# A change to a kernel

A Trainium2 kernel in Tile. Each change is traced through the code before it is run; then its result is given, and at the end why.

## The inputs

From the reference program:

~~~python
D_MODEL = 2048
BATCH = 1
SEQ = 512
DEPTH = 1
HEAD_DIM = 128
D_MIX = D_MODEL
FOX_HEADS = 8
NSA_HEADS = 8
NSA_KV_HEADS = 2
NSA_GROUP = NSA_HEADS // NSA_KV_HEADS
CMP_LEN = 32
CMP_STRIDE = 16
CMP_HIDDEN = 2 * HEAD_DIM
SLC_LEN = 64
SLC_TOPK = 16
WINDOW = 512
Q_BLOCK = 128
D_FF = ((8 * D_MODEL // 3 + 255) // 256) * 256
ROPE_THETA = 10000.0
NORM_EPS = 1e-6
MASK_VALUE = -1e30
SEL_BONUS = 1e6
D_IN = (3 * FOX_HEADS * HEAD_DIM + FOX_HEADS + NSA_HEADS * HEAD_DIM
        + 6 * NSA_KV_HEADS * HEAD_DIM + 3 * NSA_HEADS)
kernel_name = "hymba_fox_nsa_adaln_block"
_drawn_inputs = setup_inputs
def setup_inputs(seed: int = 0) -> dict:
    key = jax.random.key(seed)
    ks = jax.random.split(key, 24)
    f32 = jnp.float32
    nrm = lambda k, shape, s: jax.random.normal(k, shape, f32) * s
    L = DEPTH
    x = jax.random.normal(ks[0], (BATCH, SEQ, D_MODEL), f32)
    c = jax.random.normal(ks[1], (BATCH, D_MODEL), f32)
    offset = jax.random.randint(ks[2], (BATCH, 1), 0, 1024, dtype=jnp.int32)
    positions = offset + jnp.arange(SEQ, dtype=jnp.int32)[None, :]
    return {
        "x": x,
        "c": c,
        "positions": positions,
        "w_ada": nrm(ks[3], (L, D_MODEL, 6 * D_MODEL), 0.5 * D_MODEL ** -0.5),
        "b_ada": nrm(ks[4], (L, 6 * D_MODEL), 0.02),
        "norm_attn": 1.0 + nrm(ks[5], (L, D_MODEL), 0.02),
        "norm_ffn": 1.0 + nrm(ks[6], (L, D_MODEL), 0.02),
        "w_in": nrm(ks[7], (L, D_MODEL, D_IN), D_MODEL ** -0.5),
        "b_fgate": 2.0 + nrm(ks[8], (L, FOX_HEADS), 0.5),
        "cmp_pos": nrm(ks[9], (L, CMP_LEN, HEAD_DIM), 0.02),
        "w_kc1": nrm(ks[10], (L, CMP_LEN * HEAD_DIM, CMP_HIDDEN), (CMP_LEN * HEAD_DIM) ** -0.5),
        "w_kc2": nrm(ks[11], (L, CMP_HIDDEN, HEAD_DIM), CMP_HIDDEN ** -0.5),
        "w_vc1": nrm(ks[12], (L, CMP_LEN * HEAD_DIM, CMP_HIDDEN), (CMP_LEN * HEAD_DIM) ** -0.5),
        "w_vc2": nrm(ks[13], (L, CMP_HIDDEN, HEAD_DIM), CMP_HIDDEN ** -0.5),
        "beta_fox": 1.0 + nrm(ks[14], (L, FOX_HEADS * HEAD_DIM), 0.02),
        "beta_nsa": 1.0 + nrm(ks[15], (L, NSA_HEADS * HEAD_DIM), 0.02),
        "w_out": nrm(ks[16], (L, D_MIX, D_MODEL), D_MIX ** -0.5),
        "w_gate": nrm(ks[17], (L, D_MODEL, D_FF), D_MODEL ** -0.5),
        "w_up": nrm(ks[18], (L, D_MODEL, D_FF), D_MODEL ** -0.5),
        "w_down": nrm(ks[19], (L, D_FF, D_MODEL), D_FF ** -0.5),
        "final_norm": 1.0 + nrm(ks[20], (D_MODEL,), 0.02),
    }
def setup_inputs(seed=0):
    import zlib
    import numpy as np
    out = dict(_drawn_inputs(seed))
    spreads = {}
    factors = {'norm_attn': 8.0,
     'norm_ffn': 8.0,
     'cmp_pos': 8.0,
     'beta_fox': 8.0,
     'beta_nsa': 8.0,
     'final_norm': 2.878}
    for name, (base, spread) in spreads.items():
        noise = np.random.default_rng([zlib.crc32(name.encode()), seed]).standard_normal(out[name].shape)
        drawn = base * np.exp(spread * noise) if base else spread * noise
        out[name] = __import__('jax').numpy.asarray(drawn.astype(out[name].dtype))
    for name, factor in factors.items():
        out[name] = (out[name] * factor).astype(out[name].dtype)
    return out
~~~

## The kernel

This version passes the check below. Parts that the changes do not touch are left out, as marked.

~~~python
from contextlib import ExitStack
import numpy as np
import concourse.bass as bass
import concourse.tile as tile
from concourse import mybir
from concourse._compat import with_exitstack
F32 = mybir.dt.float32
F32R = mybir.dt.float32r
I32 = mybir.dt.int32
AF = mybir.ActivationFunctionType
OP = mybir.AluOpType
AX = mybir.AxisListType
P = 128
T = 512
NT = T // P
D = 2048
ND = D // P
DFF = 5632
HD = 128
FH = 8
NH = 8
EPS = 1e-6
ADW = 8
LAG = 2
LAGS = (3, 4, 5), (2, 3, 4)
R_C, R_D, R_F, R_V = 1.0, 1.2, 1.0, 0.6
SCALE = HD ** -0.5
NCMP = 31
C_QF, C_KF, C_VF, C_FL = 0, 1024, 2048, 3072
C_QN, C_KC, C_VC = 3080, 4104, 4360
C_KS, C_VS, C_KW, C_VW, C_GN = 4616, 4872, 5128, 5384, 5640
D_IN = 5664
MAGIC = 12582912.0
TWO_PI = 6.283185307179586
PI_C = 3.1415925
GC = 0.7978845608028654
K_ID, K_FRQ, K_NEG, K_ONE = 0, 128, 129, 257
K_TRI, K_CM, K_CN = 258, 770, 898
K_ALL = 1026
def _constants():
# ... lines 41 to 51 left out
    b = np.arange(32)[None, None, :]
    ok = (16 * b + 31 <= q) & (b < NCMP)
    c[:, K_CM:K_CM + P] = ok.reshape(P, P)
    c[:, K_CN:K_CN + P] = np.where(ok, np.float32(0), np.float32(-1e30)).reshape(P, P)
    return c
def _pi_parts():
    out, rest = [], TWO_PI
    for _ in range(3):
        e = 2.0 ** (np.floor(np.log2(rest)) - 7)
        v = np.floor(rest / e) * e
        out.append(float(v))
        rest -= v
    out.append(float(np.float32(rest)))
    return out
@with_exitstack
def hymba_block(ctx: ExitStack, tc: tile.TileContext, x, c, positions, w_ada, b_ada, norm_attn,
# ... lines 68 to 74 left out
    def pool(stack, name, bufs=1, **kw):
        return stack.enter_context(tc.tile_pool(name=name, bufs=bufs, **kw))
    con = pool(ctx, "con")
    act = pool(ctx, "act")
    wts = pool(ctx, "wts")
    ps = pool(ctx, "ps", space=bass.MemoryType.PSUM)
    dram = pool(ctx, "dram", space=bass.MemoryType.DRAM)
    n_uid = [0]
    def uid(s):
        n_uid[0] += 1
        return f"{s}_{n_uid[0]}"
    SETS = {"mm": 4, "s": 3, "o": 1}
    BANKS_A = ["mm"] * 4
    BANKS_B = ["s", "s", "s", "o"]
    ctx.enter_context(tc.manual_schedule(engines={mybir.EngineType.SP}))
    def bank(tag, shape=(P, T)):
        return ps.tile(list(shape), F32, tag=tag, name=uid("ps" + tag), bufs=SETS[tag])
    def split_ap(t):
        return t.bitcast(F32)
    cs = con.tile([P, K_TRI], F32, name="cs")
    nc.sync.dma_start(cs, cst[:, 0:K_TRI])
    ident = cs[:, K_ID:K_ID + P]
    one_col = cs[:, K_ONE:K_ONE + 1]
    ident_r = con.tile([P, P], F32R, name="ident_r")
    mneg_r = con.tile([P, P], F32R, name="mneg_r")
    md = ExitStack()
    mid = pool(md, "mid")
    st = ExitStack()
    early = pool(st, "early")
    st.enter_context(tc.manual_schedule())
    crow = early.tile([ND, P], F32, name="crow")
    nc.sync.dma_start(crow, c[0].rearrange("(q p) -> q p", p=P))
    xtok = {}
    for t in range(NT):
        for g in range(2):
            xt = early.tile([P, D // 2], F32, tag="adw", name=uid("xtok"), bufs=ADW)
            nc.sync.dma_start(xt, x[t * P:(t + 1) * P, g * 1024:(g + 1) * 1024])
            xtok[t, g] = xt
    rows1 = early.tile([P, P], F32, name="rows1")
# ... lines 114 to 116 left out
    rows2 = early.tile([64, P], F32, name="rows2")
# ... lines 118 to 121 left out
    posi = early.tile([P, T], I32, name="posi")
    nc.gpsimd.dma_start(posi, positions.to_broadcast([P, T]))
    bfg = con.tile([P, FH], F32, name="bfg")
    nc.gpsimd.dma_start(bfg, b_fgate.to_broadcast([P, FH]))
    sl = con.tile([P, ND], F32, name="sl")
    se = con.tile([P, ND], F32, name="se")
    b = bank("o")
    nc.tensor.transpose(b[:, 0:ND], crow, ident[0:ND, 0:ND])
    crow = b[:, 0:ND]
    nc.scalar.activation(se, crow, AF.Exp, scale=-1.0)
    nc.vector.tensor_scalar(se, se, 1.0, None, op0=OP.add)
    nc.vector.reciprocal(se, se)
    nc.vector.tensor_tensor(sl, crow, se, op=OP.mult)
    def rstd_of(ssum, n, name):
        v = con.tile([P, NT], F32, name=name)
        r = con.tile([P, NT], F32, name=name + "r")
        s = con.tile([P, NT], F32, name=name + "s")
        nc.vector.tensor_scalar(v, ssum, 1.0 / n, EPS, op0=OP.mult, op1=OP.add)
        nc.scalar.activation(s, v, AF.Sqrt)
        nc.vector.tensor_scalar(v, v, -0.5, None, op0=OP.mult)
        nc.vector.reciprocal(r, s)
        nc.vector.tensor_tensor(s, r, r, op=OP.mult)
        nc.vector.tensor_tensor(s, s, v, op=OP.mult)
        nc.vector.scalar_tensor_tensor(r, s, 1.5, r, op0=OP.add, op1=OP.mult)
        return r
    def rows_of(r, tag, s):
        b = bank(tag)
        for t in range(NT):
            nc.tensor.matmul(b[:, t * P:(t + 1) * P], r[:, t:t + 1].to_broadcast([P, P]), ident,
                             start=True, stop=True)
        nc.scalar.copy(s, b)
        return s
    ssq = con.tile([P, NT], F32, name="ssq")
    ssq4 = early.tile([P, NT, 4], F32, name="ssq4")
    xT = early.tile([P, ND, T], F32, name="xT")
    tags = BANKS_A + BANKS_B
    for t in range(NT):
        for g in range(4):
            src = xtok[t, g // 2][:, g % 2 * T:(g % 2 + 1) * T]
            b = bank(tags[(t * 4 + g) % 8], (P, 4, P))
            for i in range(4):
                nc.tensor.transpose(b[:, i, :], src[:, i * P:(i + 1) * P], ident)
            dst = xT[:, 4 * g:4 * g + 4, t * P:(t + 1) * P]
            junk = early.tile([P, T], F32, tag="mt", name=uid("junk"), bufs=2)
# ... lines 166 to 168 left out
            else:
                nc.vector.scalar_tensor_tensor(junk, src, 1.0, src, op0=OP.mult, op1=OP.mult,
                                               accum_out=ssq4[:, t, g:g + 1])
                nc.scalar.copy(dst, b)
    nc.vector.tensor_reduce(ssq, ssq4, axis=AX.X, op=OP.add)
    vec = con.tile([P, P + 64], F32, name="vec")
    b = bank("s")
    nc.tensor.transpose(b[:, 0:P], rows1, ident)
    nc.vector.tensor_copy(vec[:, 0:P], b[:, 0:P])
    b = bank("s")
    nc.tensor.transpose(b[:, 0:64], rows2, ident[0:64, 0:64])
    nc.vector.tensor_copy(vec[:, P:], b[:, 0:64])
    b_mod = vec[:, 0:96]
# ... lines 182 to 185 left out
    rstd1 = rows_of(rstd_of(ssq, D, "rs1"), "mm", early.tile([P, T], F32, name="rstd1"))
    mod = con.tile([P, 96], F32, name="mod")
    spare, n_split = [], [0]
    def load_w(parts, ct, nk=2, extra=None, src=None, width=T, bufs=3):
        halves = fetch_w(parts, ct, nk, extra, src, width, bufs)
        return halves()
    def fetch_w(parts, ct, nk=2, extra=None, src=None, width=T, bufs=3):
        pl = src or wts
        wr = pl.tile([P, nk, width], F32, tag="wr", name=uid("wr"), bufs=bufs)
        w = 0
        for part, n in parts:
            nc.sync.dma_start(wr[:, :, w:w + n], part(ct * nk * P, nk))
            w += n
        def halves(lo=nc.vector):
            n_split[0] += 1
            if spare and n_split[0] % 3 == 0:
                both = spare[0].tile([P, 2, nk, width], F32R, tag="wx", name=uid("wx"), bufs=1)
                wh, wl = both[:, 0], both[:, 1]
            else:
                wh = pl.tile([P, nk, width], F32R, tag="wh", name=uid("wh"), bufs=2)
                wl = pl.tile([P, nk, width], F32R, tag="wl", name=uid("wl"), bufs=2)
            todo = [(slice(0, w), wr[:, :, 0:w])]
            if extra is not None:
                e = extra[:, ct * nk:(ct + 1) * nk, :]
                todo.append((slice(w, w + e.shape[2]), e))
            for s, v in todo:
                nc.scalar.copy(wh[:, :, s], v)
                lo.tensor_tensor(wl[:, :, s], v, split_ap(wh)[:, :, s], op=OP.subtract)
            return wh, wl
        return halves
    def cols(wd, c0, n):
        def f(r0, nk):
            return wd[r0:r0 + nk * P, c0:c0 + n].rearrange("(k p) n -> p k n", p=P)
        return (f, n)
    def cols2(wd, c0, step, cnt, n):
        return [cols(wd, c0 + i * step, n) for i in range(cnt)]
    def mm_ws(dst, wh, wl, k, w0, ah, al, first, last):
        w = slice(w0, w0 + P)
        nc.tensor.matmul(dst, wh[:, k, w], ah, start=first, stop=False)
        nc.tensor.matmul(dst, wh[:, k, w], al, start=False, stop=False)
        nc.tensor.matmul(dst, wl[:, k, w], ah, start=False, stop=last)
    def mm_as(dst, wh, wl, ah, al, first, last, **kw):
        nc.tensor.matmul(dst, ah, wh, start=first, stop=False, **kw)
        nc.tensor.matmul(dst, al, wh, start=False, stop=False, **kw)
        nc.tensor.matmul(dst, ah, wl, start=False, stop=last, **kw)
# ... lines 231 to 246 left out
    def bank_pieces(out):
        kind, w0, n, b = out
        def ws(wh, wl, k, ahl, first, last):
            mm_ws(b, wh, wl, k, w0, *ahl, first, last)
        def tok(t):
            ts = slice(t * P, (t + 1) * P)
            def f(wh, wl, k, ahl, first, last):
                ah, al = ahl[0][:, ts], ahl[1][:, ts]
                if kind == "as":
                    mm_as(b[t][:, 0:n], wh[:, k, w0:w0 + n], wl[:, k, w0:w0 + n], ah, al, first, last)
                else:
                    pick = [v[:, k, 0:3 * P].rearrange("p (a b) -> p a b", b=P)[:, 0::2, :]
                            if kind == "as02" else v[:, k, w0:w0 + n] for v in (wh, wl)]
                    mm_as(b[t // 2][:, t % 2, :], pick[0], pick[1], ah, al,
                          first and t % 2 == 0, last, skip_group_check=True)
            return f
        return [ws] if kind == "ws" else [tok(t) for t in range(NT)]
    class Attention:
        def __init__(self):
            self.queue, self.wait, self.pv, self.credit = [], [], None, 0.0
        def step(self):
            if self.pv is not None:
                self.pv()
                self.pv = None
            if len(self.wait) >= LAG or (self.wait and not self.queue):
                it = self.wait.pop(0)
                it[1]()
                self.pv = it[2]
            if self.queue:
                it = self.queue.pop(0)
                it[0]()
                self.wait.append(it)
        def busy(self):
            return bool(self.queue or self.wait or self.pv)
        def run(self, n):
            self.credit += n
            while self.credit >= 1:
                self.credit -= 1
                if self.busy():
                    self.step()
        def drain(self):
            while self.busy():
                self.step()
    att = Attention()
    side_ada, side_cmp = [], []
    def pump(side, n):
        while n and side:
            try:
                next(side[0])
                n -= 1
            except StopIteration:
                side.pop(0)
    def ada_block(pl, sec, j, width, nj, raw, tag, bufs, pe=False):
        acc = pl.tile([P, width], F32, tag="acc", name=uid("acc"), bufs=2048 // (4 * width))
        c0 = sec * D + j * width
        src = w_ada[:, c0:c0 + width].rearrange("(q p) n -> p q n", p=P)
        n = width // P
        b = bank("mm") if pe else None
        fresh, opened = True, False
        for q0 in range(0, ND, nj):
            wr = raw.tile([P, nj, width], F32, tag=tag, name=uid("ad"), bufs=bufs)
            nc.sync.dma_start(wr, src[:, q0:q0 + nj, :])
            for q in range(nj):
                s = sl[:, q0 + q:q0 + q + 1]
                if pe and q % 2:
                    for i in range(n):
                        nc.tensor.matmul(b[:, i:i + 1], wr[:, q, i * P:(i + 1) * P], s,
                                         start=not opened, stop=False, skip_group_check=True)
                        opened = True
                elif fresh:
                    nc.vector.tensor_scalar(acc, wr[:, q, :], s, None, op0=OP.mult)
                    fresh = False
                else:
                    nc.vector.scalar_tensor_tensor(acc, wr[:, q, :], s, acc, op0=OP.mult, op1=OP.add)
            yield
        b = b or bank("mm" if pe else "s")
        for i in range(n):
            nc.tensor.matmul(b[:, i:i + 1], acc[:, i * P:(i + 1) * P], one_col, start=not opened, stop=True,
                             skip_group_check=True)
        m0 = sec * ND + j * n
        nc.vector.tensor_tensor(mod[:, m0:m0 + n], b[:, 0:n], b_mod[:, m0:m0 + n], op=OP.add)
    a_vec = con.tile([P, 2, ND], F32, name="a_vec")
    def scale_vec(which, i0, n):
        s0 = (1 if which == 0 else 4) * ND + i0
        nv = n_attn if which == 0 else n_ffn
        nc.vector.scalar_tensor_tensor(a_vec[:, which, i0:i0 + n], mod[:, s0:s0 + n], 1.0,
                                       nv[:, i0:i0 + n], op0=OP.add, op1=OP.mult)
    def act_tile(name, i):
        h = act.tile([P, T], F32R, tag="ah", name=uid(name + "h"), bufs=ND)
        l = act.tile([P, T], F32R, tag="al", name=uid(name + "l"), bufs=ND)
        return h, l
    def modulate(which, i, src, rb, pl):
        return modulate_b(*modulate_a(which, i, src, rb, pl))
    def modulate_a(which, i, src, rb, pl):
        sh = mod[:, (0 if which == 0 else 3) * ND + i:(0 if which == 0 else 3) * ND + i + 1]
        t = pl.tile([P, T], F32, tag="mt", name=uid("mt"), bufs=2)
        nc.vector.scalar_tensor_tensor(t, src, a_vec[:, which, i:i + 1], rb, op0=OP.mult, op1=OP.mult)
        h, l = act_tile("u", i)
        nc.scalar.activation(h, t, AF.Identity, bias=sh)
        return h, l, t, sh
    def modulate_b(h, l, t, sh):
        nc.vector.scalar_tensor_tensor(l, t, sh, split_ap(h), op0=OP.add, op1=OP.subtract)
        return h, l
    cosT = sinT = None
    def tables():
        nonlocal cosT, sinT
        nc.vector.tensor_copy(ident_r, ident)
        yield
        nc.vector.tensor_copy(mneg_r, cs[:, K_NEG:K_NEG + P])
        yield
        cosT = con.tile([P, T], F32, tag="cos", name="cosT")
        sinT = con.tile([P, T], F32, tag="sin", name="sinT")
        ang = posi.bitcast(F32)
        nc.vector.tensor_copy(ang, posi)
        yield
        nc.vector.tensor_scalar(ang, ang, cs[:, K_FRQ:K_FRQ + 1], None, op0=OP.mult)
        yield
        for dst, turn in ((sinT, 0.0), (cosT, 0.25)):
            kk = mid.tile([P, T], F32, tag="wx", name=uid("kk"))
            nc.vector.tensor_scalar(kk, ang, 1.0 / TWO_PI, turn, op0=OP.mult, op1=OP.add)
            yield
            nc.vector.tensor_scalar(kk, kk, MAGIC, None, op0=OP.add)
            yield
            nc.vector.tensor_scalar(kk, kk, MAGIC, None, op0=OP.subtract)
            yield
            cur = ang
            for pc in _pi_parts():
                nc.vector.scalar_tensor_tensor(dst, kk, -pc, cur, op0=OP.mult, op1=OP.add)
                cur = dst
                yield
            if turn:
                nc.vector.tensor_scalar(dst, dst, TWO_PI / 4, None, op0=OP.add)
                yield
            nc.vector.tensor_scalar(dst, dst, PI_C, -PI_C, op0=OP.min, op1=OP.max)
            yield
        for dst in (sinT, cosT):
            nc.scalar.activation(dst, dst, AF.Sin)
    S0 = [bank(t) for t in BANKS_B]
    S1 = [bank("mm") for _ in range(3)]
    p_qn = [cols(w_in, C_QN, 512)]
    p_cmp = [cols(w_in, C_KC, 512)]
# ... lines 388 to 390 left out
    NJ = ND // 2
    HJ = NJ // 2
    def w_pairs(j):
        s1 = fetch_w(p_s1, j, src=early, width=3 * P, bufs=2)
        if j < HJ:
            return [fetch_w(p_qn, j), s1]
        i = 2 * (j - HJ)
        return [fetch_w(p_cmp, i), s1, fetch_w(p_cmp, i + 1)]
    def unit(w, k, i, n, m, outs):
        return lambda: bank_pieces(("ws", m * P, P, outs[m]))[0](w[0], w[1], k, u[i], i == 0, i == n - 1)
    def units(w, pr, outs, n):
        return [unit(w, k, 2 * pr + k, n, m, outs) for k in range(2) for m in range(len(outs))]
    def keep_half():
        nonlocal part
        part = mid.tile([P, 4, T], F32, tag="wx", name="part")
        for m in range(4):
            if m % 2:
                nc.vector.tensor_copy(part[:, m, :], S0[m])
            else:
                nc.scalar.copy(part[:, m, :], S0[m])
        S0[:] = [bank(t) for t in BANKS_B]
    xsp = dram.tile([ND, P, T], F32, name="xsp")
    SLOTS = 8 * NJ
    def due(step, what):
        for n in range(7, SLOTS, 8):
            if step == n + LAGS[n == SLOTS - 1][what]:
                return n
    def on_dve(n):
        return n % 2 == 0
    tiles, accs, accs2, sums, halves, fetched, todo = {}, {}, {}, {}, {}, {}, []
    extra_work = tables()
    step = 0
    while step < SLOTS + 8 or todo:
        j, r = divmod(step, 8)
        if j < NJ:
            sec, q0 = (1, 0)[r // 4], 4 * (r % 4)
            tiles[step] = early.tile([P, 4, 256], F32, tag="adw", name=uid("ad"), bufs=ADW)
            c0 = sec * D + j * 256
            nc.sync.dma_start(tiles[step], w_ada[:, c0:c0 + 256].rearrange("(q p) n -> p q n", p=P)[:, q0:q0 + 4, :])
        if r == 2 and j < NJ:
            fetched[j] = w_pairs(j)
        n = step - 1
        if 0 <= n < SLOTS:
            key, q0 = n // 4, 4 * (n % 4)
            if q0 == 0:
                accs[key] = early.tile([P, 256], F32, tag="acc", name=uid("acc"), bufs=3)
            acc = accs[key]
            for q in (0, 1, 3) if on_dve(n) else (0, 1):
# ... lines 439 to 441 left out
                else:
                    nc.vector.scalar_tensor_tensor(acc, tiles[n][:, q, :], sc1, acc, op0=OP.mult, op1=OP.add)
            for q in (2,) if on_dve(n) else (2, 3):
                sc1 = sl[:, q0 + q:q0 + q + 1]
                if q0 + q == 2:
                    accs2[key] = early.tile([P, 256], F32, tag="acc2", name=uid("acc2"), bufs=3)
                    nc.scalar.activation(accs2[key], tiles[n][:, q, :], AF.Copy, scale=sc1)
                else:
                    tm = early.tile([P, 256], F32, tag="tm", name=uid("tm"), bufs=2)
                    nc.scalar.activation(tm, tiles[n][:, q, :], AF.Copy, scale=sc1)
                    nc.gpsimd.tensor_tensor(accs2[key], accs2[key], tm, op=OP.add)
        n = due(step, 0)
        if n is not None:
            jj = n // 8
            sums[jj] = bank("mm")
            for k2 in range(2):
                for av in (accs, accs2):
                    for i in range(2):
                        nc.tensor.matmul(sums[jj][:, 2 * k2 + i:2 * k2 + i + 1],
                                         av[2 * jj + k2][:, i * P:(i + 1) * P], one_col,
                                         start=k2 == 0 and av is accs and i == 0,
                                         stop=av is accs2, skip_group_check=True)
        n = due(step, 1)
        if n is not None:
            jj = n // 8
            for k2, sec in ((0, 1), (1, 0)):
                m0 = sec * ND + 2 * jj
                nc.vector.tensor_tensor(mod[:, m0:m0 + 2], sums[jj][:, 2 * k2:2 * k2 + 2], b_mod[:, m0:m0 + 2],
                                        op=OP.add)
            scale_vec(0, jj * 2, 2)
            pend = [modulate_a(0, i, xT[:, i, :], rstd1, early) for i in (2 * jj, 2 * jj + 1)]
        n = due(step, 2)
        if n is not None:
            u.extend([modulate_b(*h) for h in pend])
            jj = n // 8
            if jj < HJ:
                todo += units(halves[jj][0], jj, S0, ND // 2)
            if jj == HJ - 1:
                todo.append(keep_half)
            todo += units(halves[jj][1], jj, S1, ND)
        for _ in range(2 if step < 8 * HJ + LAGS[0][2] else 3):
            if todo:
                todo.pop(0)()
        if 0 < j <= NJ and r % 2 == 0 and r // 2 < len(fetched[j - 1]):
            i = r // 2
            w = fetched[j - 1][i](nc.vector if i == 1 and j > HJ else nc.gpsimd)
            halves.setdefault(j - 1, []).append(w)
            pr = 2 * (j - 1 - HJ) + i // 2
            if j > HJ and i != 1:
                todo += units(w, pr, S0, ND)
        if step >= 6:
            next(extra_work, None)
        step += 1
    for i in range(ND):
        nc.sync.dma_start(xsp[i], xT[:, i, :])
    st.close()
    at = ExitStack()
    pa = pool(at, "pa")
    pb = pool(at, "pb")
    ca = pa.tile([P, K_ALL - K_CM], F32, name="ca")
    nc.sync.dma_start(ca, cst[:, K_CM:])
    cmask, cneg = ca[:, 0:P], ca[:, P:]
    def sc_tile(name):
        return pa.tile([P, T], F32, tag="sc", name=uid(name), bufs=5)
    def pair(tag, bufs, name, shape=(P, T)):
        return (pa.tile(list(shape), F32R, tag=tag + "h", name=uid(name + "h"), bufs=bufs),
                pa.tile(list(shape), F32R, tag=tag + "l", name=uid(name + "l"), bufs=bufs))
    def roped(src, dst, scale, ct, snt, n):
        sw = sc_tile("sw")[:, 0:n]
        r = sc_tile("r")[:, 0:n]
        nc.scalar.activation(sw[0:64], src[64:128], AF.Copy, scale=scale)
        nc.scalar.activation(sw[64:128], src[0:64], AF.Copy, scale=scale)
        nc.vector.scalar_tensor_tensor(r, src, scale, ct, op0=OP.mult, op1=OP.mult)
        nc.gpsimd.tensor_tensor(sw, sw, snt, op=OP.mult)
        nc.gpsimd.tensor_tensor(r, r, sw, op=OP.add)
        h, l = dst
        nc.scalar.copy(h, r)
        nc.vector.tensor_tensor(l, r, split_ap(h), op=OP.subtract)
    def evac_pair(src, dst, scale=None):
        h, l = dst
        if scale is None:
            nc.scalar.copy(h, src)
            nc.vector.tensor_tensor(l, src, split_ap(h), op=OP.subtract)
        else:
            nc.scalar.activation(h, src, AF.Copy, scale=scale)
            nc.vector.scalar_tensor_tensor(l, src, scale, split_ap(h), op0=OP.mult, op1=OP.subtract)
    qn = {}
    kn = {}
    for key, bk in zip((("s", 0), ("s", 1), ("w", 0)), S1):
        kn[key] = pair("k", 6, "kn")
        roped(bk, kn[key], 1.0, cosT, sinT, T)
    def v_tiles():
        return (pb.tile([P, NT, 256], F32R, tag="vh", name=uid("vh"), bufs=2),
                pb.tile([P, NT, 256], F32R, tag="vl", name=uid("vl"), bufs=2))
    def v_banks():
        return [bank("mm", (P, 2, 256)) for _ in range(2)]
    def v_evac(bks):
        vt = v_tiles()
        for i in range(2):
            evac_pair(bks[i], (vt[0][:, 2 * i:2 * i + 2, :], vt[1][:, 2 * i:2 * i + 2, :]))
        return vt
    def q_tmp(name):
        return pa.tile([P, T], F32, tag="qh", name=uid(name), bufs=6)
    kch = pa.tile([P, 2, 32], F32R, name="kch")
    kcl = pa.tile([P, 2, 32], F32R, name="kcl")
    vch = pa.tile([P, 2, P], F32R, name="vch")
    vcl = pa.tile([P, 2, P], F32R, name="vcl")
    def compress(which, w1, w2d):
        A = mid.tile([P, 2, 16, 2, 32], F32, tag="wx", name=uid("cA"))
        for g in range(2):
            for s in range(2):
                nc.vector.tensor_tensor(
                    A[:, s, :, g, :], S0[2 * which + g].rearrange("p (b l) -> p l b", l=16),
                    posT[:, 16 * s:16 * s + 16].unsqueeze(2).to_broadcast([P, 16, 32]), op=OP.add)
        yield
        hb = [bank("s", (P, 2, NCMP)) for _ in range(2)]
        for l0 in range(0, 32, 2):
            wr = sc_tile("w1").rearrange("p (l n) -> p l n", n=256)
            nc.sync.dma_start(wr, w1[l0 * P:(l0 + 2) * P, :].rearrange("(l p) n -> p l n", p=P))
            for l in range(l0, l0 + 2):
                s = l // 16
                for m in range(2):
                    nc.tensor.matmul(hb[m], wr[:, l - l0, m * P:(m + 1) * P],
                                     A[:, s, l % 16, :, s:s + NCMP], start=l == 0, stop=l == 31)
            yield
        w2 = sc_tile("w2")[:, 0:2 * P].rearrange("p (m n) -> p m n", n=P)
        nc.sync.dma_start(w2, w2d.rearrange("(m p) n -> p m n", p=P))
        ht = pa.tile([P, 2, 2, 32], F32, name=f"ht{which}")
        nc.vector.memset(ht, 0.0)
        for m in range(2):
            g1 = pa.tile([P, 2, NCMP], F32, tag="g1", name=uid("g1"))
            g2 = pa.tile([P, 2, NCMP], F32, tag="g2", name=uid("g2"))
            nc.scalar.copy(g1, hb[m])
            nc.vector.tensor_tensor(g2, g1, g1, op=OP.mult)
            nc.vector.tensor_scalar(g2, g2, 0.044715 * GC, GC, op0=OP.mult, op1=OP.add)
            nc.vector.tensor_tensor(g2, g2, g1, op=OP.mult)
            nc.scalar.activation(g2, g2, AF.Tanh)
            nc.vector.tensor_scalar(g2, g2, 1.0, 0.5, op0=OP.add, op1=OP.mult)
            nc.vector.tensor_tensor(ht[:, m, :, 0:NCMP], g1, g2, op=OP.mult)
        yield
        if which == 0:
            b = bank("s", (P, 2, 32))
            for m in range(2):
                nc.tensor.matmul(b, w2[:, m, :], ht[:, m], start=m == 0, stop=m == 1)
            sw = pa.tile([P, 2, 32], F32, name="kcsw")
            kr = pa.tile([P, 2, 32], F32, name="kcr")
            nc.vector.memset(kr, 0.0)
            nc.scalar.copy(sw[0:64], b[64:128])
            nc.scalar.copy(sw[64:128], b[0:64])
            for g in range(2):
                nc.vector.tensor_tensor(kr[:, g, 0:NCMP], b[:, g, 0:NCMP], cosT[:, 31::16], op=OP.mult)
                nc.vector.tensor_tensor(sw[:, g, 0:NCMP], sw[:, g, 0:NCMP], sinT[:, 31::16], op=OP.mult)
                nc.vector.tensor_tensor(kr[:, g, 0:NCMP], kr[:, g, 0:NCMP], sw[:, g, 0:NCMP], op=OP.add)
            nc.scalar.copy(kch, kr)
            nc.vector.tensor_tensor(kcl, kr, split_ap(kch), op=OP.subtract)
        else:
            for g in range(2):
                b = bank("s", (P, P))
                for m in range(2):
                    hr = pa.tile([P, 4, 32], F32, tag="hr", name=uid("hr"), bufs=1)
                    nc.vector.tensor_copy(hr, ht[:, m, g:g + 1, :].to_broadcast([P, 4, 32]))
                    nc.tensor.matmul(b, hr.rearrange("p a b -> p (a b)"), w2[:, m, :],
                                     start=m == 0, stop=m == 1)
                evac_pair(b, (vch[:, g, :], vcl[:, g, :]))
        yield
    def z_qn(g, **kw):
        Z = [bank("mm") for _ in range(4)]
        gemm([cols(w_in, C_QN + 512 * g, 512)], u, ND, [("ws", i * P, P, Z[i]) for i in range(4)], **kw)
        for i in range(4):
            if g == 0:
                nc.vector.tensor_tensor(part[:, i, :], part[:, i, :], Z[i], op=OP.add)
            qn[4 * g + i] = pair("q", 6, "qn")
            roped(part[:, i, :] if g == 0 else Z[i], qn[4 * g + i], SCALE, cosT, sinT, T)
    z_qn(0, n_ada=1, k0=ND // 2, start=ND // 2)
    side_cmp.append(compress(0, w_kc1, w_kc2))
    side_cmp.append(compress(1, w_vc1, w_vc2))
    wsm = pa.tile([P, T], F32, tag="osum", name="wsm").rearrange("p (k n) -> p k n", n=32)
    nc.sync.dma_start(wsm[:, :, 0:8], w_in[:, C_FL:C_FL + 8].rearrange("(k p) n -> p k n", p=P))
    nc.sync.dma_start(wsm[:, :, 8:32], w_in[:, C_GN:C_GN + 24].rearrange("(k p) n -> p k n", p=P))
    bks = [bank("mm", (P, 288)) for _ in range(NT)]
    gemm(cols2(w_in, C_VS, 512, 2, P), u, ND, [("as", 0, 288, bks)], extra=wsm, n_cmp=5, n_ada=1)
    tri = sc_tile("tri")
    nc.sync.dma_start(tri, cst[:, K_TRI:K_TRI + T])
    zsm = pa.tile([P, NT, 32], F32, name="zsm")
    vn = {0: v_tiles()}
    for t in range(NT):
        nc.scalar.copy(zsm[:, t, :], bks[t][:, 256:288])
        evac_pair(bks[t][:, 0:256], (vn[0][0][:, t, :], vn[0][1][:, t, :]))
    lf = pa.tile([P, NT, 8], F32, name="lf")
    la = pa.tile([P, NT, 8], F32, name="la")
    lb = pa.tile([P, NT, 8], F32, name="lb")
    nc.vector.tensor_tensor(lf, zsm[:, :, 0:8], bfg[:, None, :].to_broadcast([P, NT, 8]), op=OP.add)
    nc.scalar.activation(la, lf, AF.Abs)
    nc.scalar.activation(la, la, AF.Exp, scale=-1.0)
    nc.scalar.activation(la, la, AF.Ln, bias=1.0)
    nc.vector.tensor_scalar(lb, lf, 0.0, None, op0=OP.min)
    nc.vector.tensor_tensor(lf, lb, la, op=OP.subtract)
    gate = pa.tile([P, NT, 24], F32, name="gate")
    nc.scalar.activation(gate, zsm[:, :, 8:32], AF.Exp, scale=-1.0)
    nc.vector.tensor_scalar(gate, gate, 1.0, None, op0=OP.add)
    nc.vector.reciprocal(gate, gate)
    b = bank("s")
    for t in range(NT):
        nc.tensor.matmul(b[0:8, t * P:], lf[:, t, :], tri[:, 0:T - t * P],
                         start=t == 0, stop=t == NT - 1)
    cumd = dram.tile([8, 4, T], F32, name="cumd")
    cum = [pa.tile([8, T], F32R, tag="sc", name=f"cum{i}", bufs=5) for i in range(4)]
    nc.scalar.copy(cum[0], b[0:8, :])
    nc.vector.tensor_tensor(cum[1], b[0:8, :], split_ap(cum[0]), op=OP.subtract)
    for i in range(2):
        nc.vector.tensor_scalar(cum[2 + i], split_ap(cum[i]), -1.0, None, op0=OP.mult)
    for i in range(4):
        nc.gpsimd.dma_start(cumd[:, i, :], split_ap(cum[i]))
    side_ada.extend(ada_block(pa, sec, j, 512, 2, wts, "wr", 3) for sec in (2, 3, 4) for j in range(4))
    pump(side_cmp, 1000)
    spare.append(mid)
    osp = dram.tile([FH + NH, P, T], F32, name="osp")
    osum = {}
    def branch_items(qp, kp, vp, v0, gcol, bias, pv_done, obank, first, pre=None):
        box = {}
        def score(t):
            def f():
                n = (t + 1) * P
                qs = slice(t * P, n)
                s = bank("s")[:, 0:n]
                nc.tensor.matmul(s, qp[0][:, qs], kp[0][:, 0:n], start=True, stop=False)
                nc.tensor.matmul(s, qp[0][:, qs], kp[1][:, 0:n], start=False, stop=False)
# ... lines 669 to 673 left out
                mx = pa.tile([P, 1], F32, tag="mx", name=uid("mx"), bufs=4)
                ls = pa.tile([P, 1], F32, tag="ls", name=uid("ls"), bufs=4)
                nc.vector.tensor_reduce(mx, s, axis=AX.X, op=OP.max, negate=True)
                p = sc_tile("p")[:, 0:n]
                nc.scalar.activation(p, s, AF.Exp, bias=mx, accum_out=ls)
                nc.vector.reciprocal(ls, ls)
# ... lines 680 to 684 left out
        def flip(t):
            def f():
                if t == 0:
                    for c in "hl":
                        box[c] = pb.tile([P, 3 * NT + 1, P], F32R, tag="pt" + c, name=uid("pt"), bufs=1)
                tb = bank("s", (P, NT, P))
                for k in range(t + 1):
                    nc.tensor.transpose(tb[:, k, :], box["p", t][:, k * P:(k + 1) * P], ident)
                evac_pair(tb[:, 0:t + 1, :], [box[c][:, t:4 * t + 1:3, :] for c in "hl"])
            return f
        def pv():
            if first:
                obank["o"] = bank("o")
                if pre is not None:
                    pre(obank["o"])
            n = 3 * NT
            for i, (vi, pi, k) in enumerate([(vi, 0, k) for k in range(NT) for vi in range(2)]
                                            + [(0, 1, k) for k in range(NT)]):
                nc.tensor.matmul(obank["o"][:, k * P:], vp[vi][:, k, v0:v0 + P],
                                 box["hl"[pi]][:, 4 * k:3 * k + NT, :], start=first and pre is None and i == 0,
                                 stop=pv_done is not None and i == n - 1)
            if pv_done is not None:
                pv_done(obank["o"])
        return [(score(t), flip(t), pv if t == NT - 1 else None) for t in range(NT)]
    def head_out(grp, h):
        def f(ob):
            o = sc_tile("o")
            nc.scalar.copy(o, ob)
            nc.scalar.dma_start(osp[8 * grp + h], o)
            if h == 0:
                osum[grp] = [pa.tile([P, T], F32, tag="osum", name=f"osum{grp}")]
                nc.scalar.activation(osum[grp][0], ob, AF.Square)
                return
            sq = sc_tile("sq")
            nc.scalar.activation(sq, ob, AF.Square)
            if grp == 0 and h == FH - 1:
                osum[grp].append(sq)
            else:
                nc.gpsimd.tensor_tensor(osum[grp][0], osum[grp][0], sq, op=OP.add)
        return f
    def sum_rstd(tiles, n, tag, name):
        b = bank(tag)
        for i, a in enumerate(tiles):
            for t in range(NT):
                nc.tensor.matmul(b[:, t:t + 1], a[:, t * P:(t + 1) * P], one_col, start=i == 0 and t == 0,
                                 stop=i == len(tiles) - 1, skip_group_check=True)
        return rstd_of(b[:, 0:NT], n, name)
    def nsa_items(g):
        box = {}
        def score(t):
            def f():
                qs = slice(t * P, (t + 1) * P)
                sb = bank("s", (P, 4, 32))
                for i in range(4):
                    q = qn[4 * g + i]
                    nc.tensor.matmul(sb[:, i, :], q[0][:, qs], kch[:, g, :], start=True, stop=False)
                    nc.tensor.matmul(sb[:, i, :], q[0][:, qs], kcl[:, g, :], start=False, stop=False)
                    nc.tensor.matmul(sb[:, i, :], q[1][:, qs], kch[:, g, :], start=False, stop=True)
                p = sc_tile("pc")[:, 0:P].rearrange("p (h b) -> p h b", b=32)
                mneg = cneg[:, 32 * t:32 * t + 32][:, None, :].to_broadcast([P, 4, 32])
                mone = cmask[:, 32 * t:32 * t + 32][:, None, :].to_broadcast([P, 4, 32])
                nc.vector.tensor_tensor(p, sb, mneg, op=OP.add)
                m4 = pa.tile([P, 4], F32, tag="m4", name=uid("m4"), bufs=2)
                nc.vector.tensor_reduce(m4, p, axis=AX.X, op=OP.max)
                nc.vector.tensor_tensor(p, p, m4.unsqueeze(2).to_broadcast([P, 4, 32]), op=OP.subtract)
                nc.scalar.activation(p, p, AF.Exp)
                nc.vector.tensor_tensor(p, p, mone, op=OP.mult)
                nc.vector.tensor_reduce(m4, p, axis=AX.X, op=OP.add)
                nc.vector.tensor_scalar(m4, m4, 1e-30, None, op0=OP.max)
                nc.vector.reciprocal(m4, m4)
# ... lines 755 to 758 left out
        def flip(t):
            def f():
                if t == 0:
                    box["c"] = pair("k", 6, "pc")
                qs = slice(t * P, (t + 1) * P)
                tb = bank("s", (P, P))
                nc.tensor.transpose(tb, box["p", t].rearrange("p h b -> p (h b)"), ident)
                evac_pair(tb, (box["c"][0][:, qs], box["c"][1][:, qs]))
            return f
        items = [(score(t), flip(t), None) for t in range(NT)]
        def cmp_pv(i):
            def f(ob):
                r = slice(32 * i, 32 * i + 32)
                pch, pcl = box["c"]
                nc.tensor.matmul(ob, vch[r, g, :], pch[r, :], start=True, stop=False)
                nc.tensor.matmul(ob, vch[r, g, :], pcl[r, :], start=False, stop=False)
                nc.tensor.matmul(ob, vcl[r, g, :], pch[r, :], start=False, stop=False)
            return f
# ... lines 777 to 783 left out
    bks = v_banks()
    bkk = bank("mm")
    gemm(cols2(w_in, C_VS + P, 256, 3, P), u, ND, [("ws", P, P, bkk), ("as02", 0, 2 * P, bks)],
         n_ada=1, n_att=R_C)
    kn["w", 1] = pair("k", 6, "kn")
    roped(bkk, kn["w", 1], 1.0, cosT, sinT, T)
    vn[1] = v_evac(bks)
# ... lines 791 to 793 left out
    L = R = None
    y = {}
    def mix_chunk(src, i, rb):
        nc.vector.scalar_tensor_tensor(src, src, beta[:, i:i + 1], rb, op0=OP.mult, op1=OP.mult)
        h, l = act_tile("y", i)
        nc.scalar.copy(h, src)
        eng = nc.gpsimd if i % 2 else nc.vector
        eng.tensor_tensor(l, src, split_ap(h), op=OP.subtract)
        y[i] = (h, l)
    def reload(i):
        o = sc_tile("or")
        nc.sync.dma_start(o, osp[i])
        return o
    def mix_nsa():
        while "r" not in rs_n:
            yield
        rb = rows_of(rs_n["r"], "s", q_tmp("rbn"))
        yield
        for h in range(NH):
            mix_chunk(reload(8 + h), 8 + h, rb)
            yield
    side_mix = [mix_nsa()]
    def mix_hook(ct):
        if ct >= 1:
            pump(side_mix, 1 if ct == 1 else 2)
    for pr in range(4):
        Z = [bank("mm") for _ in range(4)]
# ... lines 821 to 823 left out
        for i in range(2):
            q = pair("q", 6, "qf")
            evac_pair(Z[i], q, SCALE)
            k = pair("k", 6, "kf")
            evac_pair(Z[2 + i], k)
            qk.append((q, k))
        bks = v_banks()
# ... lines 831 to 833 left out
        if pr % 2 == 0:
            L = con.tile([P, T], F32R, tag="cos", name=uid("L"))
            R = con.tile([P, T], F32R, tag="sin", name=uid("R"))
# ... lines 837 to 852 left out
    def out_group(i0, n, tags):
        Z = [bank(t) for t in tags[:n]]
        return [cols(w_out, i0 * P, n * P)], y, ND, [("ws", m * P, P, Z[m]) for m in range(n)]
# ... lines 856 to 858 left out
    att.drain()
    rb = rows_of(sum_rstd(osum[0], FH * HD, "o", "rsf"), "o", q_tmp("rbf"))
    fox = order[8:]
    def fox_hook(ct):
        for h in fox[2 * ct:2 * ct + 2]:
            mix_chunk(reload(h), h, rb)
    g1 = out_group(4, 2, BANKS_B)
    gemm(*g1, order=order, n_ada=1, k1=8, hook=fox_hook)
    pump(side_ada, 1000)
    spare.clear()
# ... lines 869 to 872 left out
    hT = [pf.tile([P, T], F32, name=f"hT{i}") for i in range(ND)]
    def add_sq(src, i, acc, name):
        if i == 0:
            acc.append(pf.tile([P, T], F32, tag="osum", name=name))
            nc.scalar.activation(acc[0], src, AF.Square)
            return
        sq = pf.tile([P, T], F32, tag="sq", name=uid("sq"), bufs=3)
        nc.scalar.activation(sq, src, AF.Square)
        if i < ND - 2:
            nc.gpsimd.tensor_tensor(acc[0], acc[0], sq, op=OP.add)
        else:
            acc.append(sq)
    def res_add(i0, Z, sec, acc, name):
        for m in range(len(Z)):
            i = i0 + m
            nc.vector.scalar_tensor_tensor(hT[i], Z[m], mod[:, sec * ND + i:sec * ND + i + 1], hT[i],
                                           op0=OP.mult, op1=OP.add)
            if acc is not None:
                add_sq(hT[i], i, acc, name)
    hsum = []
    for i0, n, g in ((0, 4, g0), (4, 2, g1), (6, 4, BANKS_A), (10, 4, BANKS_B), (14, 2, BANKS_A)):
        k0 = 8 if i0 < 6 else 0
        if i0 >= 6:
            g = out_group(i0, n, g)
        def x_hook(ct):
            if ct == k0 // 2 + 2:
                for i in range(i0, i0 + n):
                    nc.sync.dma_start(hT[i], xsp[i])
        gemm(*g, order=order, k0=k0, hook=x_hook)
        res_add(i0, [o[3] for o in g[3]], 2, hsum, "hsum")
    scale_vec(1, 0, ND)
    rb = rows_of(sum_rstd(hsum, D, "mm", "rs2"), "mm", pf.tile([P, T], F32, tag="osum", name="rb2"))
    u2 = [modulate(1, i, hT[i], rb, pf) for i in range(ND)]
    side_ada.extend(ada_block(pf, 5, j, 512, 2, wts, "wr", 3) for j in range(4))
    phases = [range(0, 3), range(3, 6), range(6, 9), range(9, 11)]
    fsum = []
    which = [0]
    def banks4():
        which[0] ^= 1
        return [bank(t) for t in (BANKS_A if which[0] else BANKS_B)]
    for ph in phases:
        a = []
        for g in ph:
            G = banks4()
            gemm([cols(w_gate, 512 * g, 512)], u2, ND, [("ws", m * P, P, G[m]) for m in range(4)], n_ada=1)
            sg = []
            for m in range(4):
                s = pf.tile([P, T], F32, tag="sg", name=uid("sg"), bufs=5)
                nc.scalar.activation(s, G[m], AF.Silu)
                sg.append(s)
            U = banks4()
            gemm([cols(w_up, 512 * g, 512)], u2, ND, [("ws", m * P, P, U[m]) for m in range(4)], n_ada=1)
            for m in range(4):
                nc.vector.tensor_tensor(sg[m], sg[m], U[m], op=OP.mult)
                h = pf.tile([P, T], F32R, tag="fh", name=uid("fh"), bufs=12)
                l = pf.tile([P, T], F32R, tag="fl", name=uid("fl"), bufs=12)
                nc.scalar.copy(h, sg[m])
                nc.vector.tensor_tensor(l, sg[m], split_ap(h), op=OP.subtract)
                a.append((h, l))
        nk = 4 * len(ph)
        for g in range(4):
            Z = banks4()
# ... lines 935 to 940 left out
    for t in range(NT):
        for g in range(4):
            b = bank(tags[(t * 4 + g) % 8])
            for i in range(4):
                nc.tensor.transpose(b[:, i * P:(i + 1) * P], hT[4 * g + i][:, t * P:(t + 1) * P], ident)
            ot = pf.tile([P, T], F32, tag="sg", name=uid("ot"), bufs=5)
            if g % 2:
                nc.vector.tensor_scalar(ot, b, rf[:, t:t + 1], None, op0=OP.mult)
            else:
                nc.scalar.activation(ot, b, AF.Copy, scale=rf[:, t:t + 1])
            nc.sync.dma_start(out[t * P:(t + 1) * P, g * T:(g + 1) * T], ot)
    ft.close()
_INS = ["x", "c", "positions", "w_ada", "b_ada", "norm_attn", "norm_ffn", "w_in", "b_fgate", "cmp_pos",
        "w_kc1", "w_kc2", "w_vc1", "w_vc2", "beta_fox", "beta_nsa", "w_out", "w_gate", "w_up", "w_down",
        "final_norm"]
def kernel(**inputs):
# ... lines 957 to 960 left out
    for name in _INS + ["cst"]:
        a = _constants() if name == "cst" else np.ascontiguousarray(inputs[name])
        arrays[f"in_{name}_dram"] = a
        args.append(nc.dram_tensor(f"in_{name}_dram", a.shape, mybir.dt.from_np(a.dtype),
                                   kind="ExternalInput").ap())
    args.append(nc.dram_tensor("out_0_dram", (1, T, D), F32, kind="ExternalOutput").ap())
# ... lines 967 to 971 left out
~~~

## The check

Each version is built for the chip and then run in the instruction-level simulator with its race detector on. The run must end, and the outputs must be finite and agree with the reference within bounds. A version can fail by a data race, a semaphore race, a deadlock, NaN or inf, wrong values, a read of memory that it has not written, or a refusal by the build. The simulator fills memory that was never written with NaN and refuses most reads of bytes that still belong to an earlier tile. Tile gives a tile its slot at its first write; tiles of one tag take their slots in the order in which the code first writes them, while other ready work may be reordered; a deadlock over slots is found when the kernel is built.

## Change 1, to the kernel above

~~~diff
--- before.py
+++ after.py
@@ -547,37 +547,51 @@
     vch = pa.tile([P, 2, P], F32R, name="vch")
     vcl = pa.tile([P, 2, P], F32R, name="vcl")
     def compress(which, w1, w2d):
-        A = mid.tile([P, 2, 16, 2, 32], F32, tag="wx", name=uid("cA"))
-        for g in range(2):
-            for s in range(2):
+        hb = bank("s", (P, 256))
+        for s in range(2):
+            if s == 0:
+                both = mid.tile([P, 2, 16, 64], F32R, tag="wx", name=uid("cA"))
+                A = both[:, 0], both[:, 1]
+            else:
+                A = [pb.tile([P, 3 * NT + 1, P], F32R, tag="pt" + c, name=uid("cA"), bufs=1)
+                     .rearrange("p a b -> p (a b)")[:, 0:1024].rearrange("p (l b) -> p l b", b=64) for c in "hl"]
+            for g in range(2):
+                raw = q_tmp("cr").rearrange("p (l b) -> p l b", b=32)
                 nc.vector.tensor_tensor(
-                    A[:, s, :, g, :], S0[2 * which + g].rearrange("p (b l) -> p l b", l=16),
+                    raw, S0[2 * which + g].rearrange("p (b l) -> p l b", l=16),
                     posT[:, 16 * s:16 * s + 16].unsqueeze(2).to_broadcast([P, 16, 32]), op=OP.add)
-        yield
-        hb = [bank("s", (P, 2, NCMP)) for _ in range(2)]
-        for l0 in range(0, 32, 2):
-            wr = sc_tile("w1").rearrange("p (l n) -> p l n", n=256)
-            nc.sync.dma_start(wr, w1[l0 * P:(l0 + 2) * P, :].rearrange("(l p) n -> p l n", p=P))
-            for l in range(l0, l0 + 2):
-                s = l // 16
-                for m in range(2):
-                    nc.tensor.matmul(hb[m], wr[:, l - l0, m * P:(m + 1) * P],
-                                     A[:, s, l % 16, :, s:s + NCMP], start=l == 0, stop=l == 31)
+                evac_pair(raw, [v[:, :, 32 * g:32 * g + 32] for v in A])
             yield
+            for l0 in range(16 * s, 16 * s + 16, 2):
+                wr = sc_tile("w1")
+                nc.sync.dma_start(wr.rearrange("p (l n) -> p l n", n=256),
+                                  w1[l0 * P:(l0 + 2) * P, :].rearrange("(l p) n -> p l n", p=P))
+                w = pair("k", 6, "w1")
+                evac_pair(wr, w)
+                for l in range(l0, l0 + 2):
+                    for ai, wi in ((0, 0), (1, 0), (0, 1)):
+                        nc.tensor.matmul(hb[0:63], A[ai][:, l % 16, s:s + 63],
+                                         w[wi][:, (l - l0) * 256:(l - l0 + 1) * 256],
+                                         start=l == 0 and ai == wi, stop=l == 31 and wi == 1)
+                yield
         w2 = sc_tile("w2")[:, 0:2 * P].rearrange("p (m n) -> p m n", n=P)
         nc.sync.dma_start(w2, w2d.rearrange("(m p) n -> p m n", p=P))
         ht = pa.tile([P, 2, 2, 32], F32, name=f"ht{which}")
         nc.vector.memset(ht, 0.0)
+        g1 = q_tmp("g1")[0:63, 0:256]
+        g2 = q_tmp("g2")[0:63, 0:256]
+        nc.scalar.copy(g1, hb[0:63])
+        nc.vector.tensor_tensor(g2, g1, g1, op=OP.mult)
+        nc.vector.tensor_scalar(g2, g2, 0.044715 * GC, GC, op0=OP.mult, op1=OP.add)
+        nc.vector.tensor_tensor(g2, g2, g1, op=OP.mult)
+        nc.scalar.activation(g2, g2, AF.Tanh)
+        nc.vector.tensor_scalar(g2, g2, 1.0, 0.5, op0=OP.add, op1=OP.mult)
+        nc.vector.tensor_tensor(g2, g1, g2, op=OP.mult)
+        yield
+        b = bank("s", (P, 2, 64))
         for m in range(2):
-            g1 = pa.tile([P, 2, NCMP], F32, tag="g1", name=uid("g1"))
-            g2 = pa.tile([P, 2, NCMP], F32, tag="g2", name=uid("g2"))
-            nc.scalar.copy(g1, hb[m])
-            nc.vector.tensor_tensor(g2, g1, g1, op=OP.mult)
-            nc.vector.tensor_scalar(g2, g2, 0.044715 * GC, GC, op0=OP.mult, op1=OP.add)
-            nc.vector.tensor_tensor(g2, g2, g1, op=OP.mult)
-            nc.scalar.activation(g2, g2, AF.Tanh)
-            nc.vector.tensor_scalar(g2, g2, 1.0, 0.5, op0=OP.add, op1=OP.mult)
-            nc.vector.tensor_tensor(ht[:, m, :, 0:NCMP], g1, g2, op=OP.mult)
+            nc.tensor.transpose(b[:, m, 0:63], g2[:, m * P:(m + 1) * P], ident[0:63, 0:63])
+            nc.vector.tensor_copy(ht[:, m, :, 0:NCMP], b[:, m].rearrange("p (g b) -> p g b", b=32)[:, :, 0:NCMP])
         yield
         if which == 0:
             b = bank("s", (P, 2, 32))
~~~

### Trace

1. Diff by line.
 - `hb`: two (P,2,31) "s" banks become one `bank("s", (P, 256))`.
 - `A`: one F32 "wx" tile becomes, for s=0, an F32R "wx" tile [P,2,16,64], and for s=1, two `pb` tiles of tags "pth"/"ptl".
 - `raw`: new "qh" tiles. They take S0 plus `posT` and are split by `evac_pair`.
 - `w = pair("k", 6, "w1")`: w1 weights are split into "kh"/"kl".
 - Matmuls: A is now stationary (63 columns) and w is moving (256). There are three terms, written to `hb[0:63]`.
 - GELU: runs once on [63,256] in `q_tmp` tiles g1 and g2. The tag "g1"/"g2" tiles go.
 - New `bank("s", (P, 2, 64))`: two transposes, then copies into `ht`.

2. Indices. Column 32g+b holds block b of head g. For s=0 the stationary is columns 0..62, for s=1 columns 1..63. Output row 32g+b therefore sums block b at s=0 and block b+1 at s=1, which is the old `s:s+NCMP`. Row 31 mixes head 0 block 31 with head 1 block 0. Both are written by the two g trips, so it is finite. The copy takes `[:, :, 0:NCMP]`, rows 0..30 and 32..62, so row 31 is dropped and unwritten column 63 is never read.

3. Weights. `wr` is (l n) with n=256, so the slice `(l-l0)*256` is row l, with hidden units 0..255. For l=0 the triples are (0,0) start, (1,0) and (0,1) add. For l=17 there is no start and `A[..][:, 1, 1:64]` is read. For l=31, stop falls only on wi==1, the third matmul. A single group lives in the bank, 256·4 = 1024 B, below 2 KiB. `start` clears once. No other matmul uses that bank while `hb` lives. Closed.

4. Does `raw` match? 512 floats become [16,32]. S0 rearranged is [P,16,32] and `posT` broadcasts to the same. There is one PSUM input and one SBUF. The destination `v[:, :, 32*g:32*g+32]` is [P,16,32]. For s=1 the pt tile holds 13·128 = 1664 elements, and 0..1023 are used and all written. `evac_pair` unpacks a two-element list. The h read by vector comes after the scalar copy through tile tracking.

5. Question: does `hb` ever get a bank? `keep_half` gave S0 the tags s,s,s,o, so all three "s" slots are held. `hb` is first written by the l=0 matmul, and S0[0] and S0[1] are still read by the s=1 adds that stand later in the code. The l=0 matmul must wait for those adds. What do the adds wait for?
 - Their `raw` "qh" slots: qn[0..3] hold 4 of 6, the s=0 raws take the other 2, and these free once split into the "wx" tile.
 - "wx" was `part`, freed after the ropes of `z_qn(0)`.
 - Their A targets "pth"/"ptl" have no earlier holder.

 None depends on the matmul.

6. Can blocked work stand in front of them? "k" has 3 slots in `kn`, 3 left. w pairs 0..2 fill, and pair 3 waits for matmuls. SP, in manual order, stalls once "sc" (5) is full. The s=1 adds need no SP load. The `manual_schedule()` that covered all engines was entered on `st` and ended at `st.close()`. What remains is `engines={mybir.EngineType.SP}`. Vector and Scalar may therefore schedule the ready s=1 adds and splits before pair 3's copy. After them S0[0] and S0[1] are released, `hb` gets a bank, matmuls drain pairs 0..2, and SP resumes. This is a tight place but not a cycle, given that ready work may be reordered.

7. Later "s" banks, which=0. S0[2] and `hb` are held and one is free, which goes to the transpose bank. Then (P,2,32) takes `hb`'s slot, free after `nc.scalar.copy(g1, hb[0:63])`. For which=1, S0[2] and S0[3] are read at both s, `hb` takes a free slot, and nothing waits on S0. Closed.

8. Number of yields. Old: 1+16+1+1 = 19 each, 38 in total. New: 2·(1+8)+3 = 21 each. `gemm` is partly left out. If it pumps 5 on each of 8 trips, 40 trips leave the tail of compress(1) for `pump(side_cmp, 1000)`. Then its `w2` holds one "sc" slot across `tri` and four `cum` tiles. `tri` is released after the cumulative matmuls, before `cum[3]` must have a slot: 1+4 = 5 of 5. The `cum` tiles leave by gpsimd DMA, not SP. `b` for the sum and the tail's bank fit beside `hb` in three "s" slots. Closed by `bufs=5`.

9. "qh" for g1 and g2: two free slots, both live together. compress(1)'s first raw waits for g1's last read, `nc.vector.tensor_tensor(g2, g1, g2, op=OP.mult)`. The second waits for g2's, the transposes, which need only a bank. If compress(1)'s g2 lives into the tail, no q tile is first written before the 1000 pump in the printed lines. No cycle.

10. "pth"/"ptl" have bufs=1. compress(1)'s s=1 pair waits for compress(0)'s l=31 matmuls, and the later `flip` tiles wait likewise. compress(1)'s "wx" tile waits for compress(0)'s l=15 matmuls. All holders precede in code and get their inputs without the newcomer.

11. Legality. Transpose: input g2[0:63, 128], identity `ident[0:63, 0:63]`, output [128,63], all fp32 at partition 0. g2's 63 rows are all written. The two transposes use disjoint columns of one bank, and nothing accumulates. F32R stationary with 63 columns, starting 4 bytes in at s=1: aligned to the 4-byte element. The Trainium skill does not say that an odd stationary count is refused. The moving side is 256, even. No GpSimd access to PSUM is added.

12. Values. The high/low split drops only the low·low term, as elsewhere. GELU keeps its constants and works elementwise, so the transposed layout changes nothing. `ht` column 31 stays zero by `memset`.

13. Space. "wx" is 2·16·64·4 = 8192 B as before, pt, k and qh tiles fit the existing sizes, and the tags "g1"/"g2" leave `pa`. No growth.

14. Weighing. The riskiest new access is the first `hb` write while S0 fills every "s" bank. It is closed by the s=1 adds, which need only `q_tmp` and pt slots on unpinned engines. The forecast is a pass, with a build-time slot deadlock as the main remainder and an operand rule for 63 F32R columns next.

Verdict before the run: it passes the check (chance of passing: 77 in 100).

### Result

The version passed the check.

## Why change 1 passed

A near version deadlocked:

~~~text
DeadlockException: Deadlock detected!
Tile R_1060_5383 (needed by I-5385, InstMemset from kernel.py::852) is waiting for a slot of tag 'sin' of pool 'con' (bufs=1); all of that tag's slots are held by sinT_374.
Tile L_1059_5382 (needed by I-5384, InstMemset from kernel.py::851) is waiting for a slot of tag 'cos' of pool 'con' (bufs=1); all of that tag's slots are held by cosT_373.
Tile pss_401_1903 (needed by I-1919, InstMatmult from kernel.py::573) is waiting for a slot of tag 's' of pool 'ps' (bufs=3); all of that tag's slots are held by pss_217_977, pss_218_978, pss_219_979.
[cut]
~~~

From that version to this one:

~~~diff
--- before.py
+++ after.py
@@ -557,5 +557,5 @@
                      .rearrange("p a b -> p (a b)")[:, 0:1024].rearrange("p (l b) -> p l b", b=64) for c in "hl"]
             for g in range(2):
-                raw = sc_tile("cr").rearrange("p (l b) -> p l b", b=32)
+                raw = q_tmp("cr").rearrange("p (l b) -> p l b", b=32)
                 nc.vector.tensor_tensor(
                     raw, S0[2 * which + g].rearrange("p (b l) -> p l b", l=16),
@@ -579,6 +579,6 @@
         ht = pa.tile([P, 2, 2, 32], F32, name=f"ht{which}")
         nc.vector.memset(ht, 0.0)
-        g1 = sc_tile("g1")[0:63, 0:256]
-        g2 = sc_tile("g2")[0:63, 0:256]
+        g1 = q_tmp("g1")[0:63, 0:256]
+        g2 = q_tmp("g2")[0:63, 0:256]
         nc.scalar.copy(g1, hb[0:63])
         nc.vector.tensor_tensor(g2, g1, g1, op=OP.mult)
~~~

The tightest place is the first write of `hb`. At that moment S0 holds all three "s" banks, and S0[0] and S0[1] cannot be freed before the s=1 adds, which stand in the code after the eight s=0 `wr` tiles. What keeps it right is `raw = q_tmp("cr")`. The s=1 raws queue in tag "qh", where qn[0..3] hold four of six and the s=0 raws leave the other two, so they need no matmul into `hb`.

The near version wrote `raw = sc_tile("cr")`, the tag of `wr`. Tiles of one tag are first written in code order (the check's rule). Three `wr` are split into the three free "k" pairs. The next five fill "sc" (bufs=5), since their splits need "k" slots that only matmuls free. The matmuls need `hb`, `hb` needs S0's banks, and the adds need an "sc" slot behind those five. The diff also moves g1 and g2, but they are first written after the last matmul into `hb`, so they are no link of this cycle.

The message names the bank end of this: `pss_401_1903`, needed by an InstMatmult, with tag "s" held by three tiles, the count of S0's "s" banks. The printed part does not show the "sc" and "k" links; they follow from the code. The waits for 'cos' and 'sin' are likely consequences, as compress(0) still has to read cosT and sinT. Tile found the cycle while building, so no program existed.

The trace in hindsight. Steps 5 and 6 decided it: the adds' "qh" slots, pt targets and the "wx" tile need no matmul into `hb`, and 3 + 3 fills "k" while "sc" fills at 5. They name the other links of the cycle that the near version hit, though not that `raw` in "sc" would close it. Recounted: yields 19 against 21 each, A 8192 B both ways, `hb` 1024 B. Step 8 rests on a guess about the left-out `gemm` (5 on each of 8 trips), and step 9 on printed lines only. The result settles the doubts over slots and the build's view of 63 F32R columns; what a chip does with them is not run.

To carry over. When a generator keeps source banks alive past its first matmul, check that the temporaries freeing those banks do not share a tag with earlier weight tiles whose release depends on that matmul.
